# A change to a kernel

A Trainium2 kernel in Tile. Each change is traced through the code before it is run; then its result is given, and at the end why.

## The inputs

From the reference program:

~~~python
D_MODEL = 1024
BATCH = 1
SEQ = 1024
DEPTH = 1
GRID_W = 64
CTX_LEN = 256
GLA_HEADS = 4
GLA_DK = 64
GLA_DV = 128
GLA_WIDTH = GLA_HEADS * GLA_DV
GATE_RANK = 16
GATE_NORMALIZER = 16.0
CHUNK = 64
POOL_WINDOWS = (2, 4, 8, 16)
POOL_GROUP = 128
POOL_WIDTH = POOL_GROUP * len(POOL_WINDOWS)
MIX_WIDTH = GLA_WIDTH + POOL_WIDTH
Q_COLS = GLA_HEADS * GLA_DK
K_COLS = GLA_HEADS * GLA_DK
V_COLS = GLA_WIDTH
G_COLS = GLA_WIDTH
A_COLS = 2 * GATE_RANK
P_COLS = POOL_WIDTH
OFF_K = Q_COLS
OFF_V = OFF_K + K_COLS
OFF_G = OFF_V + V_COLS
OFF_A = OFF_G + G_COLS
OFF_P = OFF_A + A_COLS
IN_COLS = OFF_P + P_COLS
N_GROUPS = 4
EXPERTS_PER_GROUP = 8
N_EXPERTS = N_GROUPS * EXPERTS_PER_GROUP
TOP_K_INNER = 2
D_EXPERT = 256
EPS = 1e-6
kernel_name = "hybrid_gla_pool_hmoe_prefix_dit"
_drawn_inputs = setup_inputs
def setup_inputs(seed: int = 0) -> dict:
    key = jax.random.key(seed)
    ks = jax.random.split(key, 24)
    f32 = jnp.float32
    def nrm(k, shape, s):
        return jax.random.normal(k, shape, f32) * s
    D = D_MODEL
    return {
        "x": nrm(ks[0], (BATCH, SEQ, D), 1.0),
        "c": nrm(ks[1], (BATCH, D), 1.0),
        "ctx": nrm(ks[2], (BATCH, CTX_LEN, D), 1.0),
        "c_ctx": nrm(ks[3], (D,), 1.0),
        "w_ada": nrm(ks[4], (DEPTH, D, 6 * D), D ** -0.5),
        "b_ada": nrm(ks[5], (DEPTH, 6 * D), 0.02),
        "norm1_g": 1.0 + nrm(ks[6], (DEPTH, D), 0.02),
        "w_in": nrm(ks[7], (DEPTH, D, IN_COLS), D ** -0.5),
        "w_decay": nrm(ks[8], (DEPTH, 2, GATE_RANK, GLA_HEADS * GLA_DK), GATE_RANK ** -0.5),
        "b_decay": nrm(ks[9], (DEPTH, 2, GLA_HEADS * GLA_DK), 0.1),
        "gla_norm_g": 1.0 + nrm(ks[10], (DEPTH, GLA_DV), 0.02),
        "w_pool": nrm(ks[11], (DEPTH, len(POOL_WINDOWS), POOL_GROUP, POOL_GROUP), POOL_GROUP ** -0.5),
        "pool_scale": 1.0 + nrm(ks[12], (DEPTH, POOL_WIDTH), 0.02),
        "w_out": nrm(ks[13], (DEPTH, MIX_WIDTH, D), MIX_WIDTH ** -0.5),
        "norm2_g": 1.0 + nrm(ks[14], (DEPTH, D), 0.02),
        "w_router_group": nrm(ks[15], (DEPTH, D, N_GROUPS), D ** -0.5),
        "w_router_expert": nrm(ks[16], (DEPTH, D, N_EXPERTS), D ** -0.5),
        "w_expert_in": nrm(ks[17], (DEPTH, N_EXPERTS, D, 2 * D_EXPERT), D ** -0.5),
        "w_expert_out": nrm(ks[18], (DEPTH, N_EXPERTS, D_EXPERT, D), D_EXPERT ** -0.5),
        "final_norm_g": 1.0 + nrm(ks[19], (D,), 0.02),
    }
def setup_inputs(seed=0):
    import zlib
    import numpy as np
    out = dict(_drawn_inputs(seed))
    spreads = {}
    factors = {}
    for name, (base, spread) in spreads.items():
        noise = np.random.default_rng([zlib.crc32(name.encode()), seed]).standard_normal(out[name].shape)
        drawn = base * np.exp(spread * noise) if base else spread * noise
        out[name] = __import__('jax').numpy.asarray(drawn.astype(out[name].dtype))
    for name, factor in factors.items():
        out[name] = (out[name] * factor).astype(out[name].dtype)
    return out
~~~

## The kernel

This version passes the check below. Parts that the changes do not touch are left out, as marked.

~~~python
from contextlib import ExitStack
import concourse.bass as bass
import concourse.tile as tile
from concourse import mybir
from concourse.bass import ds
from concourse._compat import with_exitstack
F32 = mybir.dt.float32
F32R = mybir.dt.float32r
BF = mybir.dt.bfloat16
I32 = mybir.dt.int32
U32 = mybir.dt.uint32
AF = mybir.ActivationFunctionType
OP = mybir.AluOpType
AX = mybir.AxisListType
PSUM = bass.MemoryType.PSUM
DRAM = bass.MemoryType.DRAM
P = 128
D = 1024
NT = 8
NCT = 2
# ... lines 21 to 32 stand in the diff
BIG = 1.0e6
O_ID, O_MF, O_MB, O_CF, O_CB, O_DM, O_LE, O_IO = (128 * j for j in range(8))
O_TRI = 1024
O_IND = 1152
O_SEL = 1154
# ... lines 38 to 44 stand in the diff
    import numpy as np
    s = np.arange(P)[:, None]
    t = np.arange(P)[None, :]
    c = np.zeros((P, N_CST), np.float32)
    half = P // 2
    c[:, O_ID:O_ID + P] = s == t
    c[:, O_MF:O_MF + P] = ((s <= t).astype(np.float32) - (s < half)) / 16.0
    c[:, O_MB:O_MB + P] = ((s >= t).astype(np.float32) - (s >= half)) / 16.0
    c[:, O_CF:O_CF + P] = (s > t) / 16.0
    c[:, O_CB:O_CB + P] = (s < t) / 16.0
    c[:, O_DM:O_DM + P] = 1.0 + (s == t)
    c[:, O_LE:O_LE + P] = s <= t
    c[:, O_IO:O_IO + P] = t
    c[:, O_TRI:O_TRI + P] = s < t
    c[:half, O_IND] = 1.0 / 16.0
    c[half:, O_IND + 1] = 1.0 / 16.0
    for j in range(4):
        c[32 * j, O_SEL + j] = 1.0
        c[32 * j, O_S2] = 1.0
        c[32 * j + 1, O_S2 + 1] = 1.0
# ... lines 65 to 70 stand in the diff
        lo = w // 2
        hi = w - 1 - lo
        cnt = []
        for n in (16, 64):
            i = np.arange(n)
            cnt.append(np.clip(i + hi + 1, 0, n) - np.clip(i - lo, 0, n))
        inv[g] = 1.0 / (cnt[0][:, None] * cnt[1][None, :]).astype(np.float32)
    return c, inv.reshape(4, 1024)
def row_bcast(ap_row, n, parts=P):
    return bass.AP(tensor=ap_row.tensor, offset=ap_row.offset, ap=[[0, parts], [1, n]])
@with_exitstack
def hybrid_layer(ctx, tc, x, c, ctx_in, c_ctx, w_ada, b_ada, norm1_g, w_in, w_decay, b_decay, gla_norm_g,
                 w_pool, pool_scale, w_out, norm2_g, w_rg, w_re, w_e_in, w_e_out, final_g, cst_d, inv_d, out,
                 dbg=None):
    nc = tc.nc
    ve, sc, gp, te, sy = nc.vector, nc.scalar, nc.gpsimd, nc.tensor, nc.sync
    def dump(name, ap):
        if dbg is not None and name in dbg:
            sy.dma_start(dbg[name], ap)
    x = x[0]
    ctx_in = ctx_in[0]
    w_ada = w_ada[0]
    b_ada = b_ada[0]
    w_in = w_in[0]
    w_out = w_out[0]
    w_e_in = w_e_in[0]
    w_e_out = w_e_out[0]
    out = out[0]
    const = ctx.enter_context(tc.tile_pool(name="const", bufs=1))
    dram = ctx.enter_context(tc.tile_pool(name="scratch", bufs=1, space=DRAM))
    kvb_d = [dram.tile([P, 1280], F32, name=f"kvb_d{i}") for i in range(NT)]
    g_d = [dram.tile([P, 512], F32, name=f"g_d{i}") for i in range(NT)]
    mod_d = dram.tile([4096], F32, name="mod_d")
    h2_d = dram.tile([D, D], F32, name="h2_d")
    x2_d = dram.tile([D, D], F32, name="x2_d")
    tab_d = dram.tile([P, NX, 4], I32, name="tab_d")
    cst = const.tile([P, N_CST], F32, name="cst")
    ident = cst[:, O_ID:O_ID + P]
    phx = ExitStack()
    xp = phx.enter_context(tc.tile_pool(name="xp", bufs=4, side="right"))
    cc = xp.tile([16, P], F32, name="cc", bufs=1)
    vec = xp.tile([28, P], F32, name="vec", bufs=1)
    cT = const.tile([P, 8, 32], F32, name="cT")
    Acol = const.tile([P, 2, 8], F32, name="Acol")
    Scol = const.tile([P, 2, 8], F32, name="Scol")
    vcol = const.tile([P, 28], F32, name="vcol")
    n1col, pscol, shcol, sccol = vcol[:, 0:8], vcol[:, 8:12], vcol[:, 12:20], vcol[:, 20:28]
    sel2 = const.tile([P, 2], F32, name="sel2")
    mhalf = const.tile([P, 8], F32, name="mhalf")
    tri = const.tile([P, P], BF, name="tri")
    ones = const.tile([P, P], BF, name="ones")
    wr = const.tile([P, 8, 36], F32, name="wr")
    mle = cst[:, O_LE:O_LE + P].bitcast(I32)
    gnb = const.tile([P, P], F32, name="gnb")
    sc.dma_start(cc[0:8], c.rearrange("b (k p) -> (b k) p", p=P))
    sc.dma_start(cc[8:16], c_ctx.rearrange("(k p) -> k p", p=P))
    sy.dma_start(cst[:, 0:P], cst_d[:, 0:P])
    sy.dma_start(sel2, cst_d[:, O_S2:O_S2 + 2])
    sc.dma_start(vec[0:8], norm1_g.rearrange("b (k p) -> (b k) p", p=P))
    sc.dma_start(vec[8:12], pool_scale.rearrange("b (k p) -> (b k) p", p=P))
    sc.dma_start(vec[12:28], b_ada[0:2048].rearrange("(k p) -> k p", p=P))
    gp.memset(mhalf, -0.5)
    gp.memset(cT, 0.0)
    gp.memset(ones, 1.0)
    def rms_rstd(dst, ss, n, width):
        ve.tensor_scalar(dst, ss, 1.0 / width, EPS, op0=OP.mult, op1=OP.add)
        gp.tensor_tensor(dst, dst, mhalf[:, :n], OP.pow)
    def split(hi, lo, src):
        sc.activation(hi, src, AF.Copy)
        ve.tensor_tensor(lo, src, hi.bitcast(F32), OP.subtract)
    def bank(pool, tag, bufs):
        return pool.tile([P, 512], F32, name="ps_" + tag, tag=tag, bufs=bufs)
# ... lines 143 to 172 left out
    def tokproj(dst, hs, w, ks=range(8)):
        (ah, al), (bh, bl) = hs, w
        for k in ks:
            te.matmul(dst, lhsT=ah[:, k], rhs=bh[k], start=(k == 0), stop=False)
            te.matmul(dst, lhsT=ah[:, k], rhs=bl[k], start=False, stop=False)
            te.matmul(dst, lhsT=al[:, k], rhs=bh[k], start=False, stop=(k == 7))
    with tc.tile_pool(name="pp", bufs=2) as pp, tc.tile_pool(name="psP", bufs=1, space=PSUM) as psP:
# ... lines 180 to 183 left out
        def x_tile(i):
            xs = xts[i]
            junk = xp.tile([P, D], BF, name="junk", bufs=1)
# ... lines 187 to 189 left out
            rms_rstd(rstd, ss, 1, float(D))
            ve.tensor_scalar(xs, xs, rstd, None, op0=OP.mult)
            for b in range(2):
                pt = bank(psP, "tr", 2)
                for j in range(4):
                    k = 4 * b + j
                    te.transpose(pt[:, j * P:(j + 1) * P], xs[:, k * P:(k + 1) * P], ident)
                dst = hall[:, 4 * b:4 * b + 4, i * P:(i + 1) * P]
                src = pt.rearrange("p (j t) -> p j t", j=4)
                if b:
                    ve.tensor_copy(dst, src)
                else:
                    sc.activation(dst, src, AF.Copy)
# ... lines 203 to 205 left out
        pc = bank(psP, "ad", 1)
        te.transpose(pc[:, 0:16], cc, ident[:16, :16])
        te.transpose(pc[:, 16:44], vec, ident[:28, :28])
        ve.tensor_copy(cT[:, :, 0:2], pc[:, 0:16].rearrange("p (t k) -> p k t", t=2))
        ve.tensor_copy(vcol, pc[:, 16:44])
        ve.tensor_scalar(sccol, sccol, 1.0, None, op0=OP.add)
# ... lines 212 to 217 left out
        def ada_cols(kp):
            acc = bank(psP, "ad", 1)
# ... lines 220 to 226 left out
            m = bank(psP, "md", 1)
# ... lines 228 to 250 left out
        def pool_out(acc, half):
            for g in range(4):
                dst = mix[:, 4 + g, half * 512:(half + 1) * 512]
                if g % 2:
                    ve.tensor_copy(dst, acc[g])
                else:
                    sc.activation(dst, acc[g], AF.Copy)
        acc = [bank(psP, f"acc{g}", 1) for g in range(4)]
# ... lines 259 to 282 left out
        gpool = phg.enter_context(tc.tile_pool(name="gp", bufs=2, side="right"))
        wg, wg_steps = load_split(gpool, [(1024, 1536)], "wg")
        acc = [bank(psP, f"acc{g}", 1) for g in range(4)]
# ... lines 286 to 291 left out
    sy.dma_start(cst[:, P:], cst_d[:, P:])
    sc.dma_start(gnb, row_bcast(gla_norm_g[0], P))
    ve.tensor_copy(tri, cst[:, O_TRI:O_TRI + P])
    def pool_group(g):
        w = (2, 4, 8, 16)[g]
        lo = w // 2
        src = mix[:, 4 + g, :]
# ... lines 299 to 306 left out
        gp.tensor_copy(cur[:, :, lo:lo + 64], src.rearrange("p (r c) -> p r c", c=64))
        bufs = [b, a]
# ... lines 309 to 335 left out
        gp.tensor_tensor(src, y, src, OP.subtract)
# ... lines 337 to 342 left out
    with tc.tile_pool(name="psG", bufs=1, space=PSUM) as psG:
        arow = [None]
        def ada_row(g, k):
            if k == 0:
                arow[0] = bank(psG, "ad", 2)
# ... lines 348 to 359 left out
        for i in range(NT):
            hs = tile_split(i)
            pg = bank(psG, "mm", 3)
# ... lines 363 to 365 left out
            ve.tensor_tensor(gs.rearrange("p (h d) -> p h d", h=H), gs.rearrange("p (h d) -> p h d", h=H),
                             gnb[:, None, :].to_broadcast([P, H, P]), OP.mult)
# ... lines 368 to 373 left out
    smain = phs.enter_context(tc.tile_pool(name="smain", bufs=1, side="right"))
# ... lines 375 to 391 left out
    X = smain.tile([P, NT + NCT, 3, H], F32, name="X")
# ... lines 393 to 395 left out
    def dir_bcast(ap):
        return ap.rearrange("p (h d) -> p h d", h=H)[:, :, None, :].to_broadcast([P, H, 2, 64])
    def state_step(lo, n, i, prev, last):
        q = slice(lo, lo + 64)
        nxt = St[q, n % 2]
        if not last:
            for h in range(H):
                ve.scalar_tensor_tensor(nxt[:, h], prev[:, h], X[q, i, 2, h:h + 1], dS[q, i, h],
                                        op0=OP.mult, op1=OP.add)
        if i < NT:
            ve.tensor_tensor(dS[q, i], prev, X[q, i, 0, :][:, :, None].to_broadcast([64, H, P]), OP.mult)
        return nxt
    with tc.tile_pool(name="kv", bufs=2) as kv, tc.tile_pool(name="psK", bufs=1, space=PSUM) as psK:
        order = [8, 9] + list(range(NT))
        proj = {}
        st = {}
        def k_proj(n):
            hs = tile_split(order[n])
            pk = bank(psK, "pk", 2)
            tokproj(pk[:, 0:288], hs, wka)
            st[n] = dict(hs=hs, pk=pk)
        def v_proj(n, ks):
            if ks[0] == 0:
                st[n]["pv"] = bank(psK, "pv", 2)
            tokproj(st[n]["pv"], st[n]["hs"], wv, ks)
        def decay_in(n):
# ... lines 422 to 426 left out
            pa = bank(psK, "pa", 1)
            te.transpose(pa[0:33, 0:P], aext, ident)
            aT = s["aT"] = kv.tile([33, P], F32, name="aT")
            ve.tensor_copy(aT, pa[0:33, 0:P])
        def decay(n):
            s = st[n]
            pz = bank(psK, "pz", 1)
# ... lines 434 to 439 left out
            ve.scalar_tensor_tensor(la, pz, 0.0, t1, op0=OP.min, op1=OP.subtract)
        def cumulate(n):
# ... lines 442 to 445 left out
            pb = bank(psK, "pb", 1)
            for d, o in enumerate((O_MF, O_MB) if lat else (O_CF, O_CB)):
                te.matmul(hview(pb)[:, :, d, :], lhsT=cst[:, o:o + P], rhs=hview(la)[:, :, d, :],
                          start=True, stop=True)
            psm = bank(psK, "pa", 1)
            for h in range(H):
                te.matmul(psm[:, 2 * h:2 * h + 2], lhsT=la[:, h * P:(h + 1) * P], rhs=cst[:, O_IND:O_IND + 2],
# ... lines 453 to 457 left out
            sc.activation(X[0:64, i, 0:2, :], pss[0:64], AF.Exp)
            sc.activation(X[64:P, i, 0, :], pss[64:P, 1], AF.Exp)
            sc.activation(X[64:P, i, 1, :], pss[64:P, 0], AF.Exp)
            ve.tensor_tensor(X[:, i, 2, :], X[:, i, 0, :], X[:, i, 1, :], OP.mult)
            if lat:
                ve.tensor_copy(kvb[:, 0:512], pb)
        def state(n):
# ... lines 465 to 467 left out
            pd = bank(psK, "pd", 1)
# ... lines 469 to 472 left out
            if i < NT:
                ve.tensor_tensor(dS[:, i], pdv, X[:, i, 1, :][:, :, None].to_broadcast([P, H, P]), OP.mult)
            else:
                ve.tensor_copy(dS[:, i], pdv)
        def q_proj(i):
            hs = tile_split(i)
            pq = bank(psK, "pk", 2)
# ... lines 480 to 512 left out
        for n, i in enumerate([8] + list(range(NT - 1, -1, -1))):
            prev = state_step(64, n, i, prev, i == 0)
        dump("S", dS)
# ... lines 516 to 526 left out
    def logit_part(pool, i, b, src, tag):
        pt = bank(pool, tag, 3)
        for j in range(4):
            te.transpose(pt[:, j * P:(j + 1) * P], src[:, j * P:(j + 1) * P], ident)
        return pt
    def logit_mm(pool, i, b, xT):
        pl = bank(pool, "lg", 1)[:, 0:36]
# ... lines 534 to 536 left out
    def out_proj(pool, i, w):
        hh = wst.tile([P, 8, P], F32R, name="hh", bufs=2)
        hl = wst.tile([P, 8, P], F32R, name="hl", bufs=2)
        src = mix[:, :, i * P:(i + 1) * P]
        sc.activation(hh, src, AF.Copy)
        (gp if i and w is not wo else ve).tensor_tensor(hl, src, hh.bitcast(F32), OP.subtract)
        return bank(pool, "mm", 2 if w is not wo else 1), (hh, hl)
    with tc.tile_pool(name="qp", bufs=2) as qp, tc.tile_pool(name="psQ", bufs=1, space=PSUM) as psQ:
# ... lines 545 to 547 left out
        def pool_mix(g):
            for half in range(2):
                hs = slice(half * 512, (half + 1) * 512)
                po = bank(psQ, "tr", 3)
                te.matmul(po, lhsT=wpg[:, g], rhs=mix[:, 4 + g, hs], start=True, stop=True)
                sc.activation(mix[:, 4 + g, hs], po, AF.Copy, scale=pscol[:, g:g + 1])
        def router_cols():
            pt = bank(psQ, "tr", 3)
            te.transpose(pt[:, 0:24], rows, ident[:24, :24])
            col = qp.tile([P, 24], F32, name="col", bufs=1)
            ve.tensor_copy(col, pt[:, 0:24])
            ve.scalar_tensor_tensor(col[:, 8:16], col[:, 8:16], 1.0, col[:, 16:24], op0=OP.add, op1=OP.mult)
            wb = qp.tile([P, 8, 36], F32, name="wb", bufs=1)
            ve.tensor_tensor(wb, wr, col[:, 0:8][:, :, None].to_broadcast([P, 8, 36]), OP.mult)
            ve.tensor_tensor(wr, wr, col[:, 8:16][:, :, None].to_broadcast([P, 8, 36]), OP.mult)
            ve.tensor_reduce(wbs, wb.rearrange("p k n -> p n k"), AX.X, OP.add)
        def router_bias():
            pb = bank(psQ, "tr", 3)
# ... lines 566 to 583 left out
        def qk_T(i):
# ... lines 585 to 587 left out
            for dst, src in ((s["q"], s["qb"]), (s["k"], s["kb"])):
                pt = bank(psQ, "tr", 3)
                for h in range(H):
                    te.transpose(pt[:, h * P:(h + 1) * P], src[:, h * P:(h + 1) * P], ident)
                if src is s["qb"]:
                    sc.activation(dst, pt, AF.Copy)
                else:
                    ve.tensor_copy(dst, pt)
        def scores(i):
            s = at[i]
            pf, pbk = bank(psQ, "pf", 1), bank(psQ, "pb", 1)
            for d, dst in ((1, pbk), (0, pf)):
                for h in range(H):
                    te.matmul(dst[:, h * P:(h + 1) * P], lhsT=s["k"][64 * d:64 * d + 64, h * P:(h + 1) * P],
# ... lines 602 to 604 left out
            ve.copy_predicated(am, mle[:, None, :].to_broadcast([P, H, P]), pf.rearrange("p (h t) -> p h t", h=H))
            (ve if i < 2 else gp).tensor_tensor(am, am, cst[:, O_DM:O_DM + P][:, None, :].to_broadcast([P, H, P]), OP.mult)
        def mix_heads(i):
            s = at[i]
            po = bank(psQ, "po", 1)
# ... lines 610 to 616 left out
            ve.tensor_reduce(ss, og, AX.X, OP.add)
            rms_rstd(ss, ss, H, float(P))
            ve.tensor_tensor(og, po.rearrange("p (h t) -> p h t", h=H), ss[:, :, None].to_broadcast([P, H, P]), OP.mult)
            (ve if i < 2 else gp).tensor_tensor(og, og, s["g"].rearrange("p (h t) -> p h t", h=H), OP.mult)
        def mix_out(i):
            pt = bank(psQ, "tr", 3)
            for h in range(H):
                te.transpose(pt[:, h * P:(h + 1) * P], at[i]["o"][:, h], ident)
            sc.activation(mix[:, 0:4, i * P:(i + 1) * P], pt.rearrange("p (h t) -> p h t", h=H), AF.Copy)
        def out0(i):
            ts_ = slice(i * P, (i + 1) * P)
            xr = qp.tile([P, 512], F32, name="xr")
            sy.dma_start(xr, x[ts_, 0:512])
# ... lines 630 to 633 left out
            ve.tensor_tensor(x2, x2, xr, OP.add)
            sy.dma_start(x2_d[ts_, 0:512], x2)
            sc.activation(xr, x2, AF.Square, accum_out=ss0[:, i:i + 1])
        def logit0(i):
            pt = logit_part(psQ, i, 0, at[i]["x2"], "tr")
            xT = qp.tile([P, 4, P], F32, name="xT")
            sc.activation(xT, pt.rearrange("p (j t) -> p j t", j=4), AF.Copy)
# ... lines 641 to 643 left out
        with tc.manual_schedule(engines={mybir.EngineType.PE}):
# ... lines 645 to 650 left out
            for n in range(NT + 6):
# ... lines 652 to 657 left out
                if n == 6:
                    sc.dma_start(shm, row_bcast(mod_d[D:2 * D], D))
                    sc.dma_start(scm, row_bcast(mod_d[2 * D:3 * D], D))
                    for b in range(2):
                        ns = slice(b * 512, (b + 1) * 512)
                        n2b = qp.tile([P, 512], F32, name="xr")
# ... lines 664 to 670 left out
    late = ctx.enter_context(tc.tile_pool(name="late", bufs=1, side="right"))
# ... lines 672 to 674 left out
    idx_x = late.tile([P, NX], I32, name="idx_x")
    wtab_x = late.tile([P, NX], F32, name="wtab_x")
    eid_x = late.tile([P, NX], I32, name="eid_x")
    nxm = late.tile([P, 1], I32, name="nxm")
# ... lines 679 to 681 left out
    one = late
    w1p = ctx.enter_context(tc.tile_pool(name="w1p", bufs=1, side="right"))
    rt = ctx.enter_context(tc.tile_pool(name="rt", bufs=1, side="right"))
    ohall = one.tile([P, NT, 2, E], F32, name="ohall")
    ohb = one.tile([P, NT, E], BF, name="ohb")
    wgt = one.tile([P, NT, 2], F32, name="wgt")
    posall = one.tile([P, NT, 2], F32, name="posall")
    tok = one.tile([P, NT], F32, name="tok")
    rst = one.tile([P, NT], F32, name="rst")
    for i in range(NT):
        gp.tensor_scalar(tok[:, i:i + 1], cst[:, O_TOK:O_TOK + 1], float(i * P), None, op0=OP.add)
    i8 = cst[:, O_I8:O_I8 + 8]
    iota = cst[:, O_IO:O_IO + P]
    ph2 = ExitStack()
    op = ph2.enter_context(tc.tile_pool(name="op", bufs=2))
    psO = ph2.enter_context(tc.tile_pool(name="psO", bufs=1, space=PSUM))
# ... lines 698 to 701 left out
    tsum = bank(psO, "ts", 1)
    def onehot(dst, val, top, m, n):
        t = rt.tile([P, m, 8], F32, name="oh_t", tag="oh_t")[:, :, 0:n]
        for i in range(m):
            ve.scalar_tensor_tensor(t[:, i], val[:, i], top[:, i], i8[:, 0:n], op0=OP.is_ge, op1=OP.mult)
        mn = rt.tile([P, m, 1], F32, name="oh_m", tag="oh_m")
        ve.tensor_reduce(mn[:, :, 0], t, AX.X, OP.min)
        ve.tensor_tensor(dst, i8[:, None, 0:n].to_broadcast([P, m, n]), mn.to_broadcast([P, m, n]), OP.is_equal)
    def route(a, b):
        m = b - a
        rs = slice(a, b)
        def tl(name, *shape):
            return rt.tile([P, m, *shape], F32, name=name, tag=name)
        lg = lga[:, rs]
        gm = tl("gm", 1)
        ve.tensor_reduce(gm[:, :, 0], lg[:, :, 0:4], AX.X, OP.max)
        eg = tl("eg", 4)
        ve.tensor_tensor(eg, lg[:, :, 0:4], gm.to_broadcast([P, m, 4]), OP.subtract)
# ... lines 720 to 723 left out
        ve.tensor_tensor(gsel, lg[:, :, 4:36].rearrange("p i (g e) -> p i g e", g=4),
                         G[:, :, :, None].to_broadcast([P, m, 4, 8]), OP.mult)
        s8 = tl("s8", 8)
        ve.tensor_reduce(s8, gsel.rearrange("p i g e -> p i e g"), AX.X, OP.add)
# ... lines 728 to 730 left out
        yield
        O = tl("O", 2, 8)
        e2 = tl("e2", 1)
        ve.tensor_tensor(e2, top[:, :, 1:2], top[:, :, 0:1], OP.subtract)
# ... lines 735 to 739 left out
        for ch in range(2):
            ve.tensor_tensor(ohall[:, rs, ch].rearrange("p i (g e) -> p i g e", g=4),
                             G[:, :, :, None].to_broadcast([P, m, 4, 8]),
                             O[:, :, ch][:, :, None, :].to_broadcast([P, m, 4, 8]), OP.mult)
        ve.tensor_tensor(ohb[:, rs], ohall[:, rs, 0], ohall[:, rs, 1], OP.add)
        den = tl("den", 1)
        ve.tensor_reduce(den[:, :, 0], eg, AX.X, OP.add)
        ve.scalar_tensor_tensor(den, e2, 1.0, den, op0=OP.add, op1=OP.mult)
        ve.reciprocal(wgt[:, rs, 0:1], den)
        ve.tensor_tensor(wgt[:, rs, 1:2], wgt[:, rs, 0:1], e2, OP.mult)
    def counts(a, b):
        pcum = bank(psO, "cm", 1)[:, 0:(b - a) * E].rearrange("p (i e) -> p i e", e=E)
# ... lines 752 to 756 left out
    def place(a, b, pcum):
        m = b - a
        rs = slice(a, b)
        en = ve if b == NT else gp
        jk = rt.tile([P, m, 2, E], F32, name="jk", tag="jk")
        V = rt.tile([P, m, 2, 2, E], F32, name="V", tag="V")
        en.tensor_tensor(V[:, :, :, 0], ohall[:, rs],
                         tok[:, rs, None, None].to_broadcast([P, m, 2, E]), OP.mult)
        en.tensor_tensor(V[:, :, :, 1], ohall[:, rs], wgt[:, rs, :, None].to_broadcast([P, m, 2, E]), OP.mult)
        ve.tensor_tensor(jk, ohall[:, rs], pcum[:, :, None, :].to_broadcast([P, m, 2, E]), OP.mult)
        ve.tensor_reduce(posall[:, rs], jk, AX.X, OP.add)
        S = rt.tile([P, m, 2, P], F32, name="S", tag="S")
        for i in range(a, b):
            for ch in range(2):
                ve.tensor_scalar(S[:, i - a, ch], iota, posall[:, i, ch:ch + 1], None, op0=OP.is_equal)
        return V, S
    def tables(a, b, V, S):
        for i in range(a, b):
            for ch in range(2):
                te.matmul(tsum[:, 0:2 * E], lhsT=S[:, i - a, ch], rhs=V[:, i - a, ch].rearrange("p a e -> p (a e)"),
                          start=(i == 0 and ch == 0), stop=(i == NT - 1 and ch == 1))
    def finish_idx(ti, tw, ix, wt):
        em = rt.tile([P, E], F32, name="ix_e")[:, 0:ti.shape[1]]
        ve.tensor_scalar(em, ti, 0.5, BIG, op0=OP.is_lt, op1=OP.mult)
# ... lines 781 to 789 left out
    def wslab(src, n):
        t = slabs[ring[0] % len(slabs)]
        ring[0] += 1
        for k in range(2):
            q = slice(4 * k, 4 * k + 4)
            rows, cols = (slice(k * P, (k + 1) * P), slice(0, 512)) if n == 2 else (slice(0, P), slice(k * 512, k * 512 + 512))
            sy.dma_start(t[:, q], src[rows, cols].rearrange("p (q n) -> p q n", n=P))
        return t
    def expert_slab(e, j):
        src = w_e_in if j < 4 else w_e_out
        src = src[e] if isinstance(e, int) else src[ds(e, 1), :, :].rearrange("a k n -> (a k) n")
        if j < 4:
            return wslab(src[j * 256:(j + 1) * 256], 2)
        return wslab(src[(j - 4) * P:(j - 3) * P], 1)
# ... lines 804 to 809 left out
    def out1_in(i):
        ts_ = slice(i * P, (i + 1) * P)
        xr = x1[i] = op.tile([P, 512], F32, name="xr")
        sy.dma_start(xr, x[ts_, 512:1024])
# ... lines 814 to 821 left out
    def out1_rstd(i):
        ss = rst[:, i:i + 1]
        ve.tensor_tensor(ss, ss, ss0[:, i:i + 1], OP.add)
        rms_rstd(ss, ss, 1, float(D))
# ... lines 826 to 835 left out
    def logit1(i):
        pt = logit_part(psO, i, 1, x2b[i % 3][:, 512:], "tr")
        sc.activation(xTb[i % 2], pt.rearrange("p (j t) -> p j t", j=4), AF.Copy)
# ... lines 839 to 841 left out
    with tc.manual_schedule(engines={mybir.EngineType.PE, mybir.EngineType.DVE}):
# ... lines 843 to 850 left out
            tokproj(po1[n], h1[n], wo2, range(3))
            if n:
                logit1(n - 1)
            tokproj(po1[n], h1[n], wo2, range(3, 8))
            if n:
                out1_h2(n - 1)
            if n in (4, 5):
                next(rA, None)
            if n == 6:
                next(rB, None)
            if group:
                tables(*group)
                group = None
            out1_x2(n)
            if n == 6:
                group = (0, 3) + place(0, 3, counts(0, 3))
            if n:
                logit1_mm(n - 1)
            out1_rstd(n)
        i = NT - 1
        next(rB, None)
        logit1(i)
        pcum = counts(3, 5)
        out1_h2(i)
        logit1_mm(i)
        group = (3, 5) + place(3, 5, pcum)
        next(rC)
        next(rC, None)
        tables(*group)
        tables(5, 8, *place(5, 8, counts(5, 8)))
        tfin = rt.tile([P, 2 * E], F32, name="tfin")
        ve.tensor_copy(tfin, tsum[:, 0:2 * E])
        finish_idx(tfin[:, ND:E], tfin[:, E + ND:], idx[:, 0:NS], wtab[:, 0:NS])
        first = [wsplit(expert_slab(ND, j)) for j in range(4)]
    ph2.close()
    ph3 = ExitStack()
    mo = ph3.enter_context(tc.tile_pool(name="mo", bufs=2))
    for j in range(N_W2):
        slabs.append(mo.tile([P, 8, P], F32, name=f"wz{j}", bufs=1))
    psM = ph3.enter_context(tc.tile_pool(name="psM", bufs=1, space=PSUM))
    ecol = cst[:, O_IO:O_IO + E]
    cnt = one.tile([P, E], F32, name="cnt")
    rank = one.tile([E, 1], F32, name="rank")
    M = one.tile([E, E], F32, name="M")
    eid = one.tile([1, E], I32, name="eid")
    def expert_order():
        pt = bank(psM, "py", 3)
        for j in range(NT):
            te.matmul(pt[:, 0:E], lhsT=ones, rhs=ohb[:, j], start=(j == 0), stop=(j == NT - 1))
        ve.tensor_copy(cnt, pt[:, 0:E])
        key = one.tile([E, E], F32, name="key")
        t = one.tile([E, E], F32, name="key_t")
        col = one.tile([E, 1], F32, name="key_c")
        ve.scalar_tensor_tensor(key, cnt[0:E], float(E), ecol[0:E], op0=OP.mult, op1=OP.add)
        ve.tensor_scalar(key[:, ND:], ecol[0:E, ND:], -float(E), None, op0=OP.add)
        ve.tensor_tensor(t, key, ident[0:E, 0:E], OP.mult)
        ve.tensor_reduce(col, t, AX.X, OP.add)
        ve.tensor_scalar(t, key, col, None, op0=OP.is_lt)
        ve.tensor_reduce(rank, t, AX.X, OP.add)
        ve.tensor_scalar(M, cst[0:E, O_RK:O_RK + E], rank, None, op0=OP.is_equal)
    def order_tables():
        pe = bank(psM, "py", 3)
        te.matmul(pe[0:1, 0:E], lhsT=cst[0:E, O_TOK:O_TOK + 1], rhs=M, start=True, stop=True)
        ve.tensor_scalar(eid, pe[0:1, 0:E], -1.0, None, op0=OP.add)
        pt = bank(psM, "px", 1)
        for a in range(2):
            te.transpose(pt[0:E, a * P:(a + 1) * P], tfin[:, a * E:(a + 1) * E], ident)
        tT = rt.tile([E, 2, P], F32, name="tT")
        ve.tensor_copy(tT, pt[0:E, 0:2 * P].rearrange("p (a n) -> p a n", a=2))
        pt = bank(psM, "py", 3)
        for a in range(2):
# ... lines 922 to 1020 stand in the diff
        tab = one.tile([P, NX, 4], I32, name="tab")
        gp.tensor_copy(tab[:, :, 0], idx_x)
        gp.tensor_copy(tab[:, :, 1], eid_x)
        gp.tensor_copy(tab[:, :, 2].bitcast(F32), wtab_x)
        gp.tensor_copy(tab[:, :, 3], eid_x)
        sy.dma_start(tab_d, tab)
    nblk = [0]
    class Block:
        def __init__(self, ev, m, ix, wt, pre=()):
            self.ev, self.m, self.wt = ev, m, wt[0:m]
            self.pre = pre if isinstance(pre, dict) else dict(enumerate(pre))
            self.off = bass.IndirectOffsetOnAxis(ap=ix[0:m].bitcast(U32), axis=0)
        def gather(self):
            self.xg = xbufs[nblk[0] % NXB][0:self.m]
            nblk[0] += 1
            gp.indirect_dma_start(out=self.xg, out_offset=None, in_=h2_d, in_offset=self.off, bounds_check=D - 1,
                                  oob_is_err=False)
        def weights(self, j):
            if j not in self.pre:
                if callable(self.ev):
                    self.ev = self.ev()
                self.pre[j] = wsplit(expert_slab(self.ev, j))
            return self.pre[j]
        def rows(self):
            m = self.m
            xh = self.xh = wst.tile([P, 8, P], F32R, name="hh", bufs=2)[:, :, 0:m]
            xl = self.xl = wst.tile([P, 8, P], F32R, name="hl", bufs=2)[:, :, 0:m]
            nb = 8 if m <= 64 else 4
            for b in range(0, 8, nb):
                pt = bank(psM, "tx", 2)[:, 0:nb * m]
                for j in range(nb):
                    k = b + j
                    te.transpose(pt[:, j * m:(j + 1) * m], self.xg[:, k * P:(k + 1) * P], ident[0:m, 0:m])
                split(xh[:, b:b + nb], xl[:, b:b + nb], pt.rearrange("p (j t) -> p j t", j=nb))
        def w1(self, kk):
            if kk == 0:
                self.ph = bank(psM, "ph", 2)[0:self.m]
            wh, wl = self.weights(kk)
            for j in range(2):
                k = 2 * kk + j
                ns = slice(j * 512, (j + 1) * 512)
                te.matmul(self.ph, lhsT=self.xh[:, k], rhs=wh[:, ns], start=(k == 0), stop=False)
                te.matmul(self.ph, lhsT=self.xh[:, k], rhs=wl[:, ns], start=False, stop=False)
                te.matmul(self.ph, lhsT=self.xl[:, k], rhs=wh[:, ns], start=False, stop=(k == 7))
        def gate(self):
            ga = self.ga = mo.tile([P, 256], F32, name="ga")[0:self.m]
            sc.activation(ga, self.ph[:, 0:256], AF.Silu)
            ve.tensor_tensor(ga, ga, self.ph[:, 256:512], OP.mult)
        def gate_T(self):
            m = self.m
            pt = bank(psM, "tx", 2)[:, 0:2 * m]
            for j in range(2):
                te.transpose(pt[:, j * m:(j + 1) * m], self.ga[:, j * P:(j + 1) * P], ident[0:m, 0:m])
            self.gh = mo.tile([P, 2, P], F32R, name="gh")[:, :, 0:m]
            self.gl = mo.tile([P, 2, P], F32R, name="gl")[:, :, 0:m]
            split(self.gh, self.gl, pt.rearrange("p (j t) -> p j t", j=2))
        def w2(self):
            m = self.m
            py = [bank(psM, "py", 3)[0:m], bank(psM, "py", 3)[0:m]]
            for j in range(2):
                wh, wl = self.weights(4 + j)
                for n in range(2):
                    ns = slice(n * 512, (n + 1) * 512)
                    te.matmul(py[n], lhsT=self.gh[:, j], rhs=wh[:, ns], start=(j == 0), stop=False)
                    te.matmul(py[n], lhsT=self.gh[:, j], rhs=wl[:, ns], start=False, stop=False)
                    te.matmul(py[n], lhsT=self.gl[:, j], rhs=wh[:, ns], start=False, stop=(j == 1))
            y = mo.tile([P, D], F32, name="y")[0:m]
            for n in range(2):
                ns = slice(n * 512, (n + 1) * 512)
                ve.scalar_tensor_tensor(y[:, ns], py[n], self.wt, gtm[0:m, ns], op0=OP.mult, op1=OP.mult)
            gp.indirect_dma_start(out=x2_d, out_offset=self.off, in_=y, in_offset=None, bounds_check=D - 1,
                                  oob_is_err=False, compute_op=OP.add)
    def placed_expert(n):
        return lambda: sy.value_load(eid[0:1, n:n + 1], min_val=0, max_val=E - 1)
    extra = extra_blocks()
    units = []
    for n in range(E):
        m = CAPS[PLACES[n]]
        b = Block(ND + n if n < NS else placed_expert(n), min(m, P), idx[:, n:n + 1], wtab[:, n:n + 1],
                  () if n else first)
        units.append([b])
        if m > P:
            s = PLACES[n] - (E - NDB)
            units[n].append(Block(None, m - P, idx_x[:, s:s + 1], wtab_x[:, s:s + 1], b.pre))
    with tc.manual_schedule(engines={mybir.EngineType.PE}):
        for n in range(2):
            units[n][0].gather()
        expert_order()
        units[0][0].rows()
        units[0][0].w1(0)
        units[0][0].w1(1)
        order_tables()
        for n, u in enumerate(units):
            nxt, ahead = (units[n + k] if n + k < E else [] for k in (1, 2))
            for b in u:
                b.w1(2)
            early = len(u) == len(nxt) == len(ahead) == 1
            if early:
                ahead[0].gather()
            todo = list(nxt)
            if len(u) == 1 and todo:
                todo.pop(0).rows()
            for b in u:
                b.w1(3)
                if todo:
                    todo.pop(0).rows()
            if not early:
                for b in ahead:
                    b.gather()
            for b in u:
                b.gate()
            for b in nxt:
                b.w1(0)
            for b in u:
                b.gate_T()
            for b in nxt:
# ... lines 1137 to 1143 stand in the diff
        row = mo.tile([P, 4], I32, name="row")
        sy.dma_start(row, tab_d[:, ds(n, 1), :].rearrange("p a f -> p (a f)"))
        ev = sy.value_load(row[0:1, 1:2], min_val=0, max_val=E - 1)
        b = Block(ev, P, row[:, 0:1], row[:, 2:3].bitcast(F32))
        b.gather()
        b.rows()
        for kk in range(4):
            b.w1(kk)
        b.gate()
        b.gate_T()
        b.w2()
    ph3.close()
    rp.close()
    ph1.close()
    mixp.close()
    with tc.tile_pool(name="tail", bufs=2) as tl:
        fgb = tl.tile([P, D], F32, name="fgb", bufs=1)
        y1 = [tl.tile([P, D], F32, name="y1", bufs=NT) for i in range(NT)]
        for i in range(NT):
            (sy if i % 2 else sc).dma_start(y1[i], x2_d[i * P:(i + 1) * P])
            if i == 1:
                sc.dma_start(fgb, row_bcast(final_g, D))
        for i in range(NT):
            jk = tl.tile([P, D], BF, name="jk3")
            ss = tl.tile([P, 1], F32, name="ss3")
            sc.activation(jk, y1[i], AF.Square, accum_out=ss)
            rms_rstd(ss, ss, 1, float(D))
            ve.scalar_tensor_tensor(y1[i], y1[i], ss, fgb, op0=OP.mult, op1=OP.mult)
            sy.dma_start(out[i * P:(i + 1) * P], y1[i])
_INS = ["x", "c", "ctx", "c_ctx", "w_ada", "b_ada", "norm1_g", "w_in", "w_decay", "b_decay", "gla_norm_g", "w_pool",
        "pool_scale", "w_out", "norm2_g", "w_router_group", "w_router_expert", "w_expert_in", "w_expert_out",
        "final_norm_g"]
_OUTS = [((1, 1024, 1024), "float32")]
def kernel(**inputs):
    import numpy as _np
    import concourse.bacc as _bacc
    import concourse.tile as _tile
    from concourse import mybir as _mybir
    from concourse.bass_utils import run_bass_kernel_spmd as _run
    nc = _bacc.Bacc("TRN2", target_bir_lowering=False, num_devices=1)
    arrays, args = {}, []
    named = [(name, _np.ascontiguousarray(inputs[name])) for name in _INS]
    named += list(zip(("const_a", "const_b"), constants()))
    for name, a in named:
        arrays[f"in_{name}_dram"] = a
        args.append(nc.dram_tensor(f"in_{name}_dram", a.shape, _mybir.dt.from_np(a.dtype), kind="ExternalInput").ap())
    for i, (shape, dtype) in enumerate(_OUTS):
        dt = _mybir.dt.from_np(_np.dtype(dtype))
        args.append(nc.dram_tensor(f"out_{i}_dram", shape, dt, kind="ExternalOutput").ap())
    with _tile.TileContext(nc) as tc:
        hybrid_layer(tc, *args)
    r = _run(nc, [arrays], core_ids=[0])
    return r.results[0]["out_0_dram"]
~~~

## The check

Each version is built for the chip and then run in the instruction-level simulator with its race detector on. The run must end, and the outputs must be finite and agree with the reference within bounds. A version can fail by a data race, a semaphore race, a deadlock, NaN or inf, wrong values, a read of memory that it has not written, or a refusal by the build. The simulator fills memory that was never written with NaN and refuses most reads of bytes that still belong to an earlier tile. Tile gives a tile its slot at its first write; tiles of one tag take their slots in the order in which the code first writes them, while other ready work may be reordered; a deadlock over slots is found when the kernel is built.

## Change 1, to the kernel above

~~~diff
--- before.py
+++ after.py
@@ -21,12 +21,14 @@
 H = 4
 E = 32
 EPS = 1e-6
-NX = 32
+NX = 28
 NS = 5
 ND = E - NS
 CAPS = [128] * NS + [32] * 3 + [48] * 7 + [64] * 4 + [80] * 2 + [96] * 4 + [128] * 5 + [256] * 2
 NDB = 2
-PLACES = list(range(NS)) + list(range(NS + 8, E)) + list(range(NS, NS + 8))
+EST = 1
+TAIL = 4
+PLACES = list(range(NS)) + list(range(NS + TAIL, E)) + list(range(NS, NS + TAIL))
 N_W1 = 2
 N_W2 = 3
 NXB = 3
@@ -38,7 +40,8 @@
 O_I8 = 1158
 O_TOK = 1166
 O_RK = 1167
-O_X = O_RK + E
+O_CP = O_RK + E
+O_X = O_CP + E
 O_S2 = O_X + NX
 N_CST = O_S2 + 2
 def constants():
@@ -65,6 +68,7 @@
     c[:, O_I8:O_I8 + 8] = np.arange(8)[None, :] - 1000.0
     c[:, O_TOK] = np.arange(P) + 1.0
     c[:, O_RK:O_RK + E] = PLACES
+    c[:, O_CP:O_CP + E] = [CAPS[r] for r in PLACES]
     c[:, O_X:O_X + NX] = np.arange(NX)[None, :]
     inv = np.zeros((4, 16, 64), np.float32)
     for g, w in enumerate((2, 4, 8, 16)):
@@ -922,99 +926,91 @@
             te.matmul(pt[:, a * E:(a + 1) * E], lhsT=tT[:, a], rhs=M, start=True, stop=True)
         ve.tensor_copy(tfin, pt[:, 0:2 * E])
         finish_idx(tfin[:, NS:E], tfin[:, E + NS:], idx[:, NS:], wtab[:, NS:])
-    def steps(en, dst, src, tmp, pairs):
-        for n, (bound, size) in enumerate(pairs):
-            d = tmp if n else dst
-            en.tensor_scalar(d, src, float(bound), float(size), op0=OP.is_gt, op1=OP.mult)
-            if n:
-                en.tensor_tensor(dst, dst, tmp, OP.add)
-    def capacity(en, dst, rk, tmp):
-        rises = [(-1.0, CAPS[NS])] + [(r - 0.5, CAPS[r] - CAPS[r - 1]) for r in range(NS + 1, E) if CAPS[r] != CAPS[r - 1]]
-        steps(en, dst, rk, tmp, rises + [(-1.0, CAPS[0] - CAPS[NS]), (NS - 0.5, CAPS[NS] - CAPS[0])])
+    def excess(dst, src):
+        ve.tensor_scalar(dst, src, 0.0, None, op0=OP.is_gt)
+        for j in range(1, 8):
+            ve.scalar_tensor_tensor(dst, src, float(P * j), dst, op0=OP.is_gt, op1=OP.add)
     def extra_blocks():
+        ones_e = one.tile([E, P], F32, name="ones_e")
+        gp.memset(ones_e, 1.0)
+        zer = one.tile([P, E], F32, name="zer")
+        gp.memset(zer, 0.0)
+        dg = one.tile([E, 3, E], F32, name="dg")
+        cap = one.tile([E, 1], F32, name="cap")
+        ve.tensor_tensor(dg[:, 0], M, cst[0:E, O_CP:O_CP + E], OP.mult)
+        ve.tensor_reduce(cap, dg[:, 0], AX.X, OP.add)
+        ve.tensor_scalar(dg[:, 0], ident[0:E, 0:E], cap, None, op0=OP.mult)
+        ve.tensor_scalar(dg[:, 1], ident[0:E, 0:E], rank, None, op0=OP.mult)
         pt = bank(psM, "px", 1)
-        dg = one.tile([E, E], F32, name="key")
-        onf = one.tile([E, P], F32, name="onf")
-        gp.memset(onf, 1.0)
-        gp.tensor_scalar(dg, ident[0:E, 0:E], rank, None, op0=OP.mult)
-        te.matmul(pt[:, 0:E], lhsT=onf, rhs=dg, start=True, stop=True)
-        rk = one.tile([P, E], F32, name="rk")
-        ve.tensor_copy(rk, pt[:, 0:E])
+        te.matmul(pt[:, 0:2 * E], lhsT=ones_e, rhs=dg[:, 0:2].rearrange("p a e -> p (a e)"), start=True, stop=True)
         yield
+        er = one.tile([P, 3, E], F32, name="er")
+        ve.tensor_copy(er[:, 0:2], pt[:, 0:2 * E].rearrange("p (a e) -> p a e", a=2))
         over = one.tile([P, E], F32, name="over")
-        tmp = one.tile([P, E], F32, name="xtmp")
-        capacity(gp, over, rk, tmp)
-        gp.tensor_tensor(over, cnt, over, OP.subtract)
+        nx = one.tile([P, E], F32, name="nx")
+        incl = over
+        ve.tensor_tensor(over, cnt, er[:, 0], OP.subtract)
+        excess(nx, over)
+        ve.tensor_tensor_scan(incl, nx, zer, 0.0, op0=OP.add, op1=OP.add)
+        ve.tensor_tensor(er[:, 2], incl, nx, OP.subtract)
+        ve.tensor_scalar(incl, incl, float(NDB), None, op0=OP.add)
+        ve.tensor_copy(nxm, incl[:, E - 1:E])
         yield
-        nx = one.tile([P, E], F32, name="nx")
-        steps(gp, nx, over, tmp, [(P * j, 1.0) for j in range(8)])
-        zer = tmp
-        gp.memset(zer, 0.0)
-        incl = one.tile([P, E], F32, name="incl")
-        ve.tensor_tensor_scan(incl, nx, zer, 0.0, op0=OP.add, op1=OP.add)
-        yield
-        offs = nx
-        gp.tensor_tensor(offs, incl, nx, OP.subtract)
-        gp.tensor_scalar(incl, incl, float(NDB), None, op0=OP.add)
-        gp.tensor_copy(nxm, incl[:, E - 1:E])
-        cmp_ = rt.tile([P, 3, 2, P], F32, name="S", tag="S").rearrange("p a b n -> p (a b n)").bitcast(BF)
-        cmp_ = cmp_[:, 0:NX * E].rearrange("p (x e) -> p x e", e=E)
-        ve.tensor_tensor(cmp_, incl[:, None, :].to_broadcast([P, NX, E]),
-                         cst[:, O_X:O_X + NX][:, :, None].to_broadcast([P, NX, E]), OP.is_le)
-        eidf = one.tile([P, NX], F32, name="eidf")
-        ve.tensor_reduce(eidf, cmp_, AX.X, OP.add)
-        gp.tensor_scalar(eid_x, eidf, float(E - 1), None, op0=OP.min)
-        yield
+        ve.tensor_tensor(dg[:, 0], incl[0:E], ident[0:E, 0:E], OP.mult)
+        ve.tensor_reduce(cap, dg[:, 0], AX.X, OP.add)
+        ve.tensor_scalar(dg[:, 0, 0:NX], cst[0:E, O_X:O_X + NX], cap, None, op0=OP.is_ge)
+        pt = bank(psM, "px", 1)
+        te.matmul(pt[:, 0:NX], lhsT=ones_e, rhs=dg[:, 0, 0:NX], start=True, stop=True)
         obt = rt.tile([P, 3, 2, P], F32, name="S", tag="S").rearrange("p a b n -> p (a b n)")
         obt = obt[:, 0:NT * 2 * E].rearrange("p (n e) -> p n e", e=E)
         oh = ohall.rearrange("p i c e -> p (i c) e")
-        xo = one.tile([P, NT * 2], F32, name="xo")
-        xr = one.tile([P, NT * 2], F32, name="xr")
-        for dst, src in ((xo, offs), (xr, rk)):
-            gp.tensor_tensor(obt, oh, src[:, None, :].to_broadcast([P, NT * 2, E]), OP.mult)
-            ve.tensor_reduce(dst, obt, AX.X, OP.add)
+        pr = one.tile([P, 3, NT * 2], F32, name="pr")
+        for n in range(3):
+            gp.tensor_tensor(obt, oh, er[:, n][:, None, :].to_broadcast([P, NT * 2, E]), OP.mult)
             yield
+            if n == 0:
+                ve.tensor_scalar(eid_x, pt[:, 0:NX], float(E - 1), None, op0=OP.min)
+            ve.tensor_reduce(pr[:, n], obt, AX.X, OP.add)
+        pcap, prk, poff = (pr[:, n] for n in range(3))
         pf_ = posall.rearrange("p i c -> p (i c)")
-        q = one.tile([P, NT * 2], F32, name="q")
-        tm = one.tile([P, NT * 2], F32, name="tm")
-        fl = one.tile([P, NT * 2], F32, name="fl")
-        slot = one.tile([P, NT * 2], F32, name="slot")
-        sec = one.tile([P, NT * 2], F32, name="sec")
-        xb = one.tile([P, NT * 2], F32, name="xb")
-        capacity(gp, q, xr, tm)
-        gp.tensor_tensor(q, pf_, q, OP.subtract)
+        q, tm, fl, slot, sec = (one.tile([P, NT * 2], F32, name=f"xq{j}") for j in range(5))
+        xb = q
+        ve.tensor_tensor(q, pf_, pcap, OP.subtract)
+        ve.tensor_scalar(tm, q, 1.0, None, op0=OP.add)
+        excess(fl, tm)
+        ve.tensor_scalar(tm, fl, 0.5, None, op0=OP.is_lt)
+        ve.scalar_tensor_tensor(sec, pf_, P - 0.5, tm, op0=OP.is_gt, op1=OP.mult)
+        ve.tensor_scalar(tm, fl, 0.5, None, op0=OP.is_gt)
         yield
-        steps(gp, fl, q, tm, [(P * j - 0.5, 1.0) for j in range(8)])
-        yield
-        gp.tensor_scalar(sec, pf_, P - 0.5, None, op0=OP.is_gt)
-        gp.tensor_scalar(tm, fl, 0.5, None, op0=OP.is_lt)
-        gp.tensor_tensor(sec, sec, tm, OP.mult)
-        gp.tensor_scalar(tm, tm, -1.0, 1.0, op0=OP.mult, op1=OP.add)
-        gp.tensor_tensor(xo, xo, fl, OP.add)
-        gp.tensor_scalar(xo, xo, float(NDB - 1 + 100), None, op0=OP.add)
-        gp.tensor_tensor(xo, xo, tm, OP.mult)
-        gp.tensor_scalar(fl, fl, float(-P), float(P), op0=OP.mult, op1=OP.add)
-        gp.tensor_tensor(q, q, fl, OP.add)
-        gp.tensor_tensor(q, q, tm, OP.mult)
-        gp.tensor_scalar(slot, pf_, float(-P), None, op0=OP.add)
-        gp.tensor_tensor(slot, slot, sec, OP.mult)
-        gp.tensor_tensor(slot, slot, q, OP.add)
-        gp.tensor_scalar(xr, xr, float(100 - (E - NDB)), None, op0=OP.add)
-        gp.tensor_tensor(xr, xr, sec, OP.mult)
-        gp.tensor_tensor(xb, xo, xr, OP.add)
-        gp.tensor_scalar(xb, xb, -100.0, None, op0=OP.add)
+        ve.tensor_tensor(poff, poff, fl, OP.add)
+        ve.scalar_tensor_tensor(poff, poff, float(NDB - 1 + 100), tm, op0=OP.add, op1=OP.mult)
+        ve.tensor_scalar(fl, fl, float(-P), float(P), op0=OP.mult, op1=OP.add)
+        ve.tensor_tensor(q, q, fl, OP.add)
+        ve.tensor_tensor(q, q, tm, OP.mult)
+        ve.scalar_tensor_tensor(slot, pf_, float(-P), sec, op0=OP.add, op1=OP.mult)
+        ve.tensor_tensor(slot, slot, q, OP.add)
+        ve.scalar_tensor_tensor(prk, prk, float(100 - (E - NDB)), sec, op0=OP.add, op1=OP.mult)
+        ve.scalar_tensor_tensor(xb, poff, -100.0, prk, op0=OP.add, op1=OP.add)
         px = bank(psM, "px", 1)
-        for n in range(NT * 2):
+        for i in range(0, NT, 2):
+            ox = rt.tile([P, 4, NX], F32, name="ox")
+            ve.tensor_tensor(ox, cst[:, None, O_X:O_X + NX].to_broadcast([P, 4, NX]),
+                             xb[:, 2 * i:2 * i + 4, None].to_broadcast([P, 4, NX]), OP.is_equal)
+            V = rt.tile([P, 4, 2, NX], F32, name="Vx")
+            gp.tensor_tensor(V[:, :, 1], ox, wgt[:, i:i + 2].rearrange("p i c -> p (i c)")[:, :, None]
+                             .to_broadcast([P, 4, NX]), OP.mult)
+            for j in range(2):
+                gp.tensor_scalar(V[:, 2 * j:2 * j + 2, 0], ox[:, 2 * j:2 * j + 2], tok[:, i + j:i + j + 1], None,
+                                 op0=OP.mult)
             yield
-            i, ch = divmod(n, 2)
-            S = rt.tile([P, P], F32, name="Sx", bufs=2)
-            gp.tensor_scalar(S, iota, slot[:, n:n + 1], None, op0=OP.is_equal)
-            V = rt.tile([P, 2, NX], F32, name="Vx", bufs=2)
-            xi = cst[:, O_X:O_X + NX]
-            gp.tensor_scalar(V[:, 0], xi, xb[:, n:n + 1], tok[:, i:i + 1], op0=OP.is_equal, op1=OP.mult)
-            gp.tensor_scalar(V[:, 1], xi, xb[:, n:n + 1], wgt[:, i, ch:ch + 1], op0=OP.is_equal, op1=OP.mult)
-            te.matmul(px[:, 0:2 * NX], lhsT=S, rhs=V.rearrange("p a e -> p (a e)"), start=(n == 0), stop=(n == 15))
-        yield
+            for j in range(4):
+                n = 2 * i + j
+                S = rt.tile([P, P], F32, name="Sx", bufs=2)
+                gp.tensor_scalar(S, iota, slot[:, n:n + 1], None, op0=OP.is_equal)
+                te.matmul(px[:, 0:2 * NX], lhsT=S, rhs=V[:, j].rearrange("p a e -> p (a e)"), start=(n == 0),
+                          stop=(n == NT * 2 - 1))
+                if j % 2:
+                    yield
         tfx = rt.tile([P, 2 * NX], F32, name="tfx")
         ve.tensor_copy(tfx, px[:, 0:2 * NX])
         finish_idx(tfx[:, 0:NX], tfx[:, NX:], idx_x, wtab_x)
@@ -1137,7 +1133,7 @@
                 b.w1(1)
             for b in u:
                 b.w2()
-            for _ in range(2 if n >= 2 else 0):
+            for _ in range(EST if n >= 2 else 0):
                 next(extra, None)
     nxv = nc.values_load(nxm[0:1, 0:1], min_val=NDB, max_val=NX)
     with tc.For_i(NDB, nxv) as n:
~~~

### Trace

1. Hunk by hunk.
 - Constants: `NX` 32 to 28, `EST = 1`, `TAIL = 4`, and a reordered `PLACES`.
 - Offsets: `O_CP` (32 columns) goes in before `O_X`, and `constants()` fills it.
 - `steps` and `capacity` become `excess`.
 - `extra_blocks` is rewritten: pool `one` gets `ones_e`, `zer`, `dg`, `cap`, `er`, `pr`, `xq0..4`; pool `rt` gets `ox` and a wider `Vx`; PSUM tag `px` is written three times.
 - The main loop calls `next(extra, None)` `EST` times for each n >= 2.

2. Constants. `PLACES` is 0..4, then 9..31 (23 values), then 5..8: 32 entries, each rank once. `N_CST` grows by 32 - 4 = 28 columns, 112 bytes. `O_X = O_CP + E` keeps the regions disjoint. `sy.dma_start(cst[:, P:], cst_d[:, P:])` fills the new columns, and `cst_d` gets its shape from the array. Index and data agree.

3. Does the generator finish in time with one step per unit? Yields: one after the first matmul, one after `nxm`, three in `for n in range(3)`, one after `tm`, which makes 6. `for i in range(0, NT, 2)` makes 4 trips with one yield after V and two at j = 1, 3, so 12. The total is 18, so the 19th call runs to the end. Calls come at n = 2..31, 30 of them, so the 19th is at n = 20. The table and `sy.dma_start(tab_d, tab)` are traced before `For_i`.

4. Is `idx_x` read before it is written? `CAPS[r]` is 256 for r = 30, 31. In the new `PLACES`, rank 9 stands at 5, so rank 30 stands at 26 and rank 31 at 27. Unit 26 is gathered as `ahead` in trip n = 24, unit 27 in trip 25. `finish_idx(tfx[:, 0:NX], ...)` is traced at the end of trip 20. The write precedes the read by four trips. `Block.__init__` only makes an AP of `idx_x`, so it reads nothing.

5. Capacities. `M[e, j]` is 1 where `PLACES[j] == rank[e]`. Multiplying by column j holding `CAPS[PLACES[j]]` and summing gives `CAPS[rank[e]]`. `dg[:, 0]` and `dg[:, 1]` then become diagonals of capacity and rank. The matmul with `ones_e` [32,128] and a [32,64] operand broadcasts them to all 128 partitions. One nonzero term per sum keeps the small integers. `dg[:, 2]` is neither written nor read, so NaN cannot come from it.

6. Excess counts. The old sum was `over > 128j` for j = 0..7; `excess` starts with `> 0.0` and adds j = 1..7. For over = -3 it gives 0, for 1 it gives 1, for 129 it gives 2. `incl = over` overwrites `over` in the scan, but the inputs are `nx` and `zer`, and nothing needs the old `over`. `er[:, 2] = incl - nx` is taken before `NDB` is added. That leaves the exclusive offset, as before.

7. Expert of each extra block. `cap` is rewritten with `incl[e] + 2`; `dg[:, 0, 0:NX]` is `x >= cap[e]`, and the matmul sums over the 32 experts. The old form summed `incl <= x` along the free axis. For x = 27 both count experts whose end is at most 27. `min` with 31 goes to `eid_x`, VectorE reading PSUM, which the Trainium skill's PSUM page allows. NX = 28 fits in the 32 columns of `dg`.

8. Does the `px` tag tangle? `order_tables` reads its bank into `tT`. Tile 1 is read by the copy into `er`, tile 2 by the `eid_x` op at n == 0, and only then is the accumulating `px` written. Each reader is traced before the next writer. Banks: `py` 3, `px` 1, `tx` 2, `ph` 2, eight in all. Matmuls between the sixteen `px` ones go to other banks, so their start flags clear nothing there.

9. Per-choice arithmetic. `pr` rows 0, 1, 2 are capacity, rank and offset, matching `pcap, prk, poff`; the third reduce follows its yield and precedes `poff`. With q = -1, tm = 0 and fl = 0; q = 0 gives 1; q = 127 gives tm = 128, fl = 1; q = 128 gives 2. The old test `q > 128j - 0.5` agrees on integers. `sec` uses `fl < 0.5` and `tm` is then `fl > 0.5`, the old complement. `(poff + fl + 101) * tm`, `(prk + 70) * sec`, and their sum less 100 match the old lines. `xb = q` is written after `slot` has consumed q.

10. Batched selectors. At i = 0, V rows 0..3 are choices n = 0..3; `tok[:, 0]` scales rows 0, 1 and `tok[:, 1]` rows 2, 3. At i = 6, `xb[:, 12:16]`, `wgt[:, 6:8]` and tok 6, 7 serve n = 12..15, with stop at 15. `wgt[:, i:i + 2]` flattens to four adjacent values. `V[:, j]` flattens to 56 columns, tokens then weights, which `tfx[:, 0:NX]` and `tfx[:, NX:]` split. All 224 words of a row of V are written before the first matmul on it.

11. Slots. `ox` and `Vx` have one slot each. The new `ox` waits for GpSimd's reads of the old one, the new V for four matmuls already earlier in the fixed PE order. `Sx` has two slots and each S is consumed by its own matmul before the next is traced. `obt` is one tile reused three times with tracked reads. No wait points forward in PE's order.

12. Engine legality. GpSimd touches only SBUF, `obt`, V and S among it. `ones_e`, `dg`, `cap`, `M` and `cst[0:E]` all start at partition 0. The integer writes `nxm` and `eid_x` convert integral floats.

13. Space. `one` loses about 1.5 KiB and gains about 1.9 KiB; `rt` gains about 0.8 KiB; `cst` 112 bytes. Growth is roughly 1.3 KiB per partition, and the total cannot be formed because pool lines are left out.

14. Could `max_val=NX` be exceeded? With 2048 choices and sorted capacities summing to 3024, 26 overflow blocks would need overflow in nearly every expert. Trips beyond the two reserved blocks should be few.

15. Double blocks now at n = 26, 27 instead of 22, 23. Neighbours are again single at 25 and 28, so the `hh`, `ph` and `xbufs` rotation has the same shape, shifted.

16. Forecast: the arithmetic carries over exactly. The riskiest new access is the gather of unit 26's second block through `idx_x` in trip 24, closed by `finish_idx` in trip 20. The residual risk is the uncounted SBUF total. A pass is expected.

Verdict before the run: it passes the check (chance of passing: 88 in 100).

### Result

The version passed the check.

## Why change 1 passed

A near version read memory that it had not written, or went out of bounds:

~~~text
RuntimeError: Attempt to read data for sbuf tensor idx_x_3653 (id: 437) accessed memory that's potentially conflicting with
  - dS_1401 (line 396, id: 220)
~~~

From that version to this one:

~~~diff
--- before.py
+++ after.py
@@ -28,5 +28,6 @@
 NDB = 2
 EST = 1
-PLACES = list(range(NS)) + list(range(NS + 8, E)) + list(range(NS, NS + 8))
+TAIL = 4
+PLACES = list(range(NS)) + list(range(NS + TAIL, E)) + list(range(NS, NS + TAIL))
 N_W1 = 2
 N_W2 = 3
~~~

The change spreads `extra_blocks` over one `next(extra, None)` per trip (`EST = 1`). The riskiest access is therefore the first gather that indexes through `idx_x`, in the second block of a unit with `CAPS` 256.

The generator has 18 yields: six before the selector loop and three in each of its four trips. Its 19th call writes `idx_x` through `finish_idx`. Calls start at n = 2, so that call falls at the end of trip 20.

Here `TAIL = 4` puts ranks 30 and 31 at units 26 and 27. They are gathered as `ahead` in trips 24 and 25, after the write.

In the near version `NS + 8` puts rank 30 at unit 22. Its second block is gathered in trip 20 by `for b in ahead: b.gather()`, which stands before `next(extra, None)`. That read has no earlier write. This matches the message, where `idx_x` conflicts with bytes of the earlier `dS`; that it is unit 22's gather is likely, since the message names only the tensor. The two versions differ only in the `PLACES` lines.

The deciding rule comes from the code's trace order, and the message fits it: in straight code, and without a manual dependency, Tile orders a read only behind a write already traced.

On a chip. No chip run of this version is shown, and a pass in the simulator leaves that open.

The trace in hindsight. Steps 3 and 4 decided it: 18 yields, `finish_idx` in trip 20, the gather of unit 26 in trip 24; all recount correctly. Step 13 holds in "`one` loses about 1.5 KiB and gains about 1.9 KiB": the removed tiles make 1536 bytes and the new ones 1924. The difference of 388 bytes leaves its total of roughly 1.3 KiB standing. Step 13 could not form the SBUF total because pool lines are left out, and the pass settles that doubt. Step 14's "Trips beyond the two reserved blocks should be few" is a guess; the pass does not count the trips, and shows only that the version held for these inputs.

To carry over. When a change alters how many steps per trip a generator gets, or how many yields it has, count the call that writes its result and compare that trip, and the place within the trip, with the first lookahead gather that reads it.
